# A change to a kernel

A Trainium2 kernel in Tile. Each change is traced through the code before it is run; then its result is given, and at the end why.

## The inputs

From the reference program:

~~~python
D_MODEL = 1024
BATCH = 1
SEQ = 256
DEPTH = 2
GRID_W = 64
CTX_LEN = 256
HEAD_DIM = 64
ROPE_THETA = 10000.0
RMS_EPS = 1e-6
LN_EPS = 1e-5
NEG_INF = -1e30
Q_BLOCK = 128
MLA_HEADS = 4
MLA_Q_LORA = 256
MLA_KV_LORA = 128
MLA_NOPE = 64
MLA_ROPE = 32
MLA_V = 64
GQA_Q_HEADS = 4
GQA_KV_HEADS = 2
WINDOW = 128
W_BLOCK = 128
S5_CHANNELS = 256
S5_GROUP = 16
S5_GROUPS = S5_CHANNELS // S5_GROUP
S5_STATE = 64
S5_DT_MIN = 1e-3
S5_DT_MAX = 1e-1
GMLP_WIDTH = 256
GMLP_CHUNK = 128
GMLP_GROUPS = 4
GMLP_GROUP_DIM = GMLP_WIDTH // GMLP_GROUPS
N_BRANCH = 4
BRANCH_WIDTH = 256
D_FF = 2816
MACARON_WEIGHT = 0.5
N_MOD = 9
MOD_CTX_LAST = 5
SEG_WIDTHS = (MLA_KV_LORA, MLA_ROPE, GQA_KV_HEADS * HEAD_DIM, GQA_KV_HEADS * HEAD_DIM, S5_CHANNELS, MLA_Q_LORA, GQA_Q_HEADS * HEAD_DIM, 2 * GMLP_WIDTH, N_BRANCH * D_MODEL)
N_CTX_SEGS = 5
kernel_name = 'hybrid_prefix_dit_trunk'
F32 = jnp.float32
_first_inputs = setup_inputs
_narrow_inputs = setup_inputs
~~~

The reference program's inputs, by name, type and shape:

~~~text
x: float32 [1, 256, 1024]
c: float32 [1, 1024]
ctx: float32 [1, 256, 1024]
c_ctx: float32 [1024]
w_ada: float32 [2, 1024, 9216]
b_ada: float32 [2, 9216]
norm_pre: float32 [2, 3, 1024]
norm_post: float32 [2, 3, 1024]
w_ffn_in: float32 [2, 2, 1024, 5632]
w_ffn_out: float32 [2, 2, 2816, 1024]
w_in: float32 [2, 1024, 5792]
mla_q_norm: float32 [2, 256]
mla_w_uq: float32 [2, 256, 384]
mla_kv_norm: float32 [2, 128]
mla_w_ukv: float32 [2, 128, 512]
gqa_sink: float32 [2, 4]
s5_lam_re: float32 [2, 2, 16, 64]
s5_lam_im: float32 [2, 2, 16, 64]
s5_log_dt: float32 [2, 2, 16]
s5_b_re: float32 [2, 2, 16, 64, 16]
s5_b_im: float32 [2, 2, 16, 64, 16]
s5_c_re: float32 [2, 2, 16, 16, 64]
s5_c_im: float32 [2, 2, 16, 16, 64]
s5_d: float32 [2, 256]
s5_w_glu: float32 [2, 256, 512]
s5_b_glu: float32 [2, 512]
gmlp_norm: float32 [2, 256]
gmlp_w_s: float32 [2, 4, 128, 128]
gmlp_b_s: float32 [2, 4, 128]
w_branch: float32 [2, 4, 256, 1024]
w_out: float32 [2, 1024, 1024]
~~~

## The kernel

This version passes the check below. Parts that the changes do not touch are left out, as marked.

~~~python
import math
from contextlib import ExitStack
from itertools import zip_longest
from types import SimpleNamespace
import concourse.bass as bass
from concourse import mybir
F32 = mybir.dt.float32
F32R = mybir.dt.float32r
I32 = mybir.dt.int32
AF = mybir.ActivationFunctionType
OP = mybir.AluOpType
PSUM = bass.MemoryType.PSUM
P = 128
D = 1024
DFF = 2816
# ... lines 16 to 59 left out
    ps = pool.tile(sh, F32, tag="s_ps", name="s_ps")
# ... lines 61 to 98 left out
class _Any:
# ... lines 100 to 109 left out
class Ring:
    def __init__(self, K, tag, raw_elems, sub_elems, nraw, nsub, log):
        self.K, self.tag, self.re, self.se, self.nraw, self.nsub = K, tag, raw_elems, sub_elems, nraw, nsub
        self.raws, self.subs, self.uses = log
        self.at, self.raw_dst, self.slots = {}, {}, []
        self.n_raw = self.n_sub = self.loaded = self.done = 0
        self.tiles, self.parts, self.dst, self.placed = {}, {}, {}, set()
        self.pool = self.eng = None
    def raw(self, view, a, b):
        if self.K.rec:
            self.raws.append((view, a, b))
            self.uses.append(0)
        self.n_raw += 1
        return self.n_raw - 1
    def pump(self):
        nc = self.K.nc
        while self.loaded < len(self.raws):
            t = self.raw_dst.pop(self.loaded, None)
            if t is None:
                if len(self.slots) == self.nraw:
                    if self.uses[self.slots[0]]:
                        break
                    self.slots.pop(0)
                self.slots.append(self.loaded)
                t = self.pool.tile([P, self.re], F32, tag=self.tag + "raw", name=self.tag + "raw", bufs=self.nraw)
            view, a, b = self.raws[self.loaded]
            r = t[:, :a * b].rearrange("p (a b) -> p a b", a=a)
            nc.sync.dma_start(r, view)
            self.tiles[self.loaded], self.at[self.loaded] = r, self.K.clock
            self.loaded += 1
    def tile(self, h):
        if self.K.rec:
            self.uses[h] += 1
            return _Any()
        self.pump()
        return self.tiles[h]
    def used(self, h):
        if not self.K.rec:
            self.uses[h] -= 1
            self.pump()
    def ahead(self, n):
        if self.K.rec:
            return
        K = self.K
        while self.done < len(self.subs):
# ... lines 155 to 161 left out
            self.pump()
            if h >= self.loaded or (self.done > self.n_sub and K.clock < self.at[h] + 5.0):
                break
            r = fn(self.tiles[h])
# ... lines 166 to 172 left out
            if K.hi_eng is None:
                K.nc.scalar.activation(h3, r, AF.Copy)
# ... lines 175 to 180 left out
        self.pump()
# ... lines 182 to 188 left out
    def sub(self, h, fn, a, b, la=None):
        if self.K.rec:
            self.subs.append((h, fn, a, b))
# ... lines 192 to 197 left out
class Task:
    def __init__(self, gen, wake):
        self.gen, self.wake, self.done = gen, wake, False
# ... lines 201 to 205 left out
def add_task(K, gen, delay=0.0):
    t = Task(gen, K.clock + delay)
    K.tasks.append(t)
    return t
# ... lines 210 to 216 left out
def finish(K, t):
    while not t.done:
        t.step(K.clock)
def rstd(K, out, x, n):
    v = K.nc.vector
    sq = K.sm.tile([P, 8], F32, tag="rq", name="rq")[:, :n]
    t = K.sm.tile([P, 8], F32, tag="rt", name="rt")[:, :n]
# ... lines 224 to 228 left out
def mm3(K, out, ahi, alo, bhi, blo, first, last):
    mm = K.nc.tensor.matmul
    mm(out, ahi, bhi, start=first, stop=False)
    mm(out, ahi, blo, start=False, stop=False)
    mm(out, alo, bhi, start=False, stop=last)
def transpose(K, out, x):
    n = x.shape[0]
    K.nc.tensor.transpose(out, x, K.ident[:n, :n])
def mm_tile(K):
    return K.ps_mm.tile([P, 512], F32, tag="mm", name="mm")
def aux_tile(K):
    return K.ps_aux.tile([P, 512], F32, tag="aux", name="aux")
def t2k(K, name="t2k"):
    return K.tp.tile([P, 512], F32, tag="t2k", name=name)
# ... lines 243 to 250 stand in the diff
            l, c, k = self.chunks[self.loaded]
            self.K.nc.sync.dma_start(self.places[self.loaded % len(self.places)],
                                     self.K.w_ada[l, P * k:P * k + 2 * P, D * c:D * c + D].rearrange("(i p) c -> p i c", p=P))
            self.loaded += 1
    def run(self, every, bank=aux_tile):
# ... lines 256 to 263 stand in the diff
        for k in range(0, 8, 2):
            w = self.places[self.n % len(self.places)]
            for i in range(2):
                for b in range(2):
                    o = 64 * i + 32 * b
                    nc.tensor.matmul(ps[o:o + 32, :], self.K.sc[:, k + i, :], w[:, i, 512 * b:512 * b + 512], start=k == 0, stop=k == 6,
                                     tile_position=(0, o))
            self.n += 1
            self.pump()
            yield self.every[self.n % 2]
        ev = t2k(self.K, "ev")
        nc.scalar.activation(ev, ps, AF.Copy)
        return ev
    def norm(self, l, s):
        K, nc, v = self.K, self.K.nc, self.K.nc.vector
        for j in range(2):
            ev = yield from self.sums()
            if j == 0:
                A, B = (K.sm.tile([P, 8, 2], F32, tag=t, name=t, bufs=2) for t in ("mA", "mB"))
            yield 6.5
            pt = self.bank(K)
            for k in range(4):
                transpose(K, pt[:, P * k:P * k + P], ev[:, P * k:P * k + P])
            p5 = pt.rearrange("p (k i b r) -> p k i b r", k=4, i=2, b=2)
            bb = K.bT[:, l, 24 * s + 8 * j:24 * s + 8 * j + 8].rearrange("p (b k) -> p k b", b=2)
            o = (B, A)[j].rearrange("p (b k) s -> p k b s", b=2)
            v.tensor_tensor(out=o, in0=p5[:, :, 0, :, 0:2], in1=bb.unsqueeze(3).to_broadcast([P, 4, 2, 2]), op=OP.add)
# ... lines 291 to 315 stand in the diff
        K.nc.gpsimd.dma_start(G[:, st, :], K.gd[l, s][st:st + 1].rearrange("o q c -> o (q c)").to_broadcast([P, D]))
def square_sum(K, src, acc):
    jk = K.sm.tile([P, 512], F32, tag="jk", name="jk", bufs=1)
    K.nc.scalar.activation(jk[:, :src.shape[-1]], src, AF.Square, scale=1.0 / 32.0, accum_out=acc)
class PreNorm:
    def __init__(self, K, l, s):
        self.K, self.l, self.s = K, l, s
        self.hi = K.hp.tile([P, 8, 512], F32R, tag="hThi", name="hThi")
        self.lo = K.hp.tile([P, 8, 512], F32R, tag="hTlo", name="hTlo")
        self.ss, self.rst, self.xs, self.pts = {}, {}, {}, {}
    def square(self, t, h):
        K = self.K
        st = t // 2
        if st not in self.ss:
            self.ss[st] = K.sm.tile([P, 2, 2], F32, tag="pn_ss", name="pn_ss", bufs=2)
        if not K.rec:
            square_sum(K, K.x[:, t, 512 * h:512 * h + 512], self.ss[st][:, t % 2, h:h + 1])
    def stats(self, st):
        K = self.K
        ss = self.ss[st]
        rs = K.sm.tile([P, 2], F32, tag="pn_rs", name="pn_rs", bufs=2)
        rst = K.sm.tile([P, 2], F32, tag="pn_rst", name="pn_rst", bufs=2)
        K.nc.vector.scalar_tensor_tensor(out=rs, in0=ss[:, :, 0], scalar=RMS_EPS, in1=ss[:, :, 1], op0=OP.add, op1=OP.add)
        rstd(K, rst, rs, 2)
        self.rst[st] = rst
    def scale(self, st, h):
        K = self.K
        for t in range(2):
            xs = t2k(K, "xs")
            K.nc.vector.tensor_scalar(out=xs, in0=K.x[:, 2 * st + t, 512 * h:512 * h + 512], scalar1=self.rst[st][:, t:t + 1],
                                      scalar2=None, op0=OP.mult)
            self.xs[h, t] = xs
    def transpose(self, st, h, bank=aux_tile):
        K = self.K
        pts = [bank(K) for _ in range(2)]
        for b in range(4):
            for t in range(2):
                o = 256 * (b % 2) + P * t
                transpose(K, pts[b // 2][:, o:o + P], self.xs[h, t][:, P * b:P * b + P])
        self.pts[h] = pts
    def modulate(self, st, h, los=None, dve=()):
        K, nc = self.K, self.K.nc
        los = los or (nc.vector, nc.vector)
        A, B = K.AB[self.l, self.s]
        for bp in range(2):
            h32 = t2k(K, "h32")
            b0 = 4 * h + 2 * bp
            for k in range(2):
                o, p = h32[:, 256 * k:256 * k + 256], self.pts[h][bp][:, 256 * k:256 * k + 256]
                a, b = A[:, b0 + k, st:st + 1], B[:, b0 + k, st:st + 1]
                if bp in dve:
                    nc.vector.tensor_scalar(out=o, in0=p, scalar1=a, scalar2=b, op0=OP.mult, op1=OP.add)
                else:
                    nc.scalar.activation(o, p, AF.Identity, scale=a, bias=b)
            hv = h32.rearrange("p (k c) -> p k c", k=2)
            oh = self.hi[:, b0:b0 + 2, 256 * st:256 * st + 256]
            nc.vector.tensor_copy(oh, hv)
            los[bp].tensor_tensor(out=self.lo[:, b0:b0 + 2, 256 * st:256 * st + 256], in0=hv, in1=oh.bitcast(F32), op=OP.subtract)
def natural_out(K, y1, lhi, llo, nk, wview, tiles, G, nxt, hold, free):
    nc = K.nc
    v = nc.vector
    ss = K.sm.tile([P, 4, 2], F32, tag="po_ss", name="po_ss", bufs=1)
    rw = K.sm.tile([P, 8], F32, tag="po_rst", name="po_rst", bufs=1)
# ... lines 379 to 381 left out
    while k < nk:
# ... lines 383 to 398 left out
    def first(t):
        square_sum(K, pss[t], ss[:, t, 1:2])
        z1[t] = t2k(K, "z1")
        v.tensor_tensor(out=z1[t], in0=pss[t], in1=G[:, t // 2, 512:1024], op=OP.mult)
    def update(ts):
        a, n = ts[0], len(ts)
        rs = K.sm.tile([P, 2], F32, tag="po_rs", name="po_rs")[:, :n]
        v.scalar_tensor_tensor(out=rs, in0=ss[:, a:a + n, 0], scalar=RMS_EPS, in1=ss[:, a:a + n, 1], op0=OP.add, op1=OP.add)
        rstd(K, r[:, a:a + n], rs, n)
        for t in ts:
            for h, z in ((1, z1[t]), (0, y1[:, t, :])):
# ... lines 410 to 413 left out
                elif nxt is None:
                    nc.sync.dma_start(K.out[0, P * t:P * t + P, 512 * h:512 * h + 512], xv)
    pn = None
# ... lines 417 to 419 left out
    for h in range(2):
        pss = {t: mm_tile(K) for t in tiles}
        nh = len(hold) if h == 1 and hold and len(tiles) > 2 else min(3 + h * len(hold), n)
        for i in range(n - nh):
            s = piece(i, h, None if h == 1 and hold else min(K.W.nsub - 1, n - 1 - i))
            for t in tiles:
                part(pss[t], s, t)
        if h == 0:
            subs = [piece(i, h, n - 1 - i) for i in range(n - nh, n)]
            for t in tiles:
                for j, s in enumerate(subs):
                    part(pss[t], s, t)
                    if t == tiles[-1]:
                        K.W.ahead(j)
                square_sum(K, pss[t], ss[:, t, 0:1])
                v.tensor_tensor(out=y1[:, t, :], in0=pss[t], in1=G[:, t // 2, 0:512], op=OP.mult)
            nc.scalar.activation(warm, K.ident[:, 0:1], AF.Sqrt)
            continue
        if nxt is not None:
            pn = nxt()
        lo_eng = K.lo_eng
        if len(tiles) == 2:
# ... lines 442 to 444 left out
            for t in tiles:
# ... lines 446 to 449 left out
                first(t)
                update([t])
            if pn is not None:
                pn.stats(0)
                for q in range(2):
                    pn.scale(0, q)
# ... lines 456 to 458 left out
        else:
            subs = []
            for i in range(n - nh, n):
                subs.append(piece(i, h, min(K.W.nsub - 1, n - 1 - i)))
                part(pss[0], subs[-1], 0)
            K.lo_eng = nc.gpsimd
            first(0)
# ... lines 466 to 468 left out
            first(1)
# ... lines 470 to 472 left out
            pn.scale(0, 0)
            pn.scale(0, 1)
# ... lines 475 to 477 left out
            first(2)
# ... lines 479 to 487 left out
            first(3)
            update([3])
            pn.stats(1)
        K.lo_eng, K.hi_eng = lo_eng, None
    return pn
def ctx_norm(K, pn):
    for h in range(2):
        pn.scale(1, h)
        pn.transpose(1, h)
    for h in range(2):
        pn.modulate(1, h, (K.nc.vector, K.nc.gpsimd))
class FfnPools:
    def __init__(self, K, l, f, nt, prep):
        self.es, self.pstack = ExitStack(), ExitStack()
        N = P * nt
        self.gp = self.es.enter_context(K.tc.tile_pool(name=f"fg{l}{f}", bufs=1))
        self.pa = self.es.enter_context(K.tc.tile_pool(name=f"hidA{l}{f}", bufs=1))
        self.hidden = lambda dt: [self.pa.tile([P, 11, N], dt, tag=f"ha{k}", name=f"ha{k}") for k in range(2)]
        self.ptask = None
        if prep:
            pp = self.pstack.enter_context(K.tc.tile_pool(name=f"prep{l}", bufs=1))
# ... lines 509 to 515 stand in the diff
    w_in, w_out = K.w_ffn_in[l, f], K.w_ffn_out[l, f]
    hi, lo = pn.hi, pn.lo
    if pools is None:
        pools = FfnPools(K, l, f, nt, prep)
    gp, ha, ptask, pstack = pools.gp, pools.hidden(F32R), pools.ptask, pools.pstack
# ... lines 521 to 527 stand in the diff
            for b in range(8):
                if b == 4 and half_way is not None:
                    half_way()
                mm3(K, ps[:, c0:c1], whi[:, b, :], wlo[:, b, :], hi[:, b, c0:c1], lo[:, b, c0:c1], b == 0, b == 7)
                if (b == 3 and c1 - c0 == 512) or b == 7:
                    tick(K, 2.6)
        early = []
        n_early = 3 if nt == 4 else 0
        sas = []
        blocks = [(c, part, n) for c in range(11) for part in range(2) for n in range(2)]
        def evacuate(c, part, n, ps):
            if part == 0:
                sa = t2k(K, "sa")
                nc.scalar.activation(sa[:, :N], ps[:, :N], AF.Silu)
                sas.append(sa)
# ... lines 543 to 546 left out
            nc.scalar.activation(hh, g[:, :N], AF.Copy)
            nc.vector.tensor_tensor(out=hid(1, 2 * c + n), in0=g[:, :N], in1=hh.bitcast(F32), op=OP.subtract)
        for i, (c, part, n) in enumerate(blocks):
# ... lines 550 to 555 left out
            if n == 0:
                c0 = part * DFF + 256 * c
                r = K.W.raw(w_in[:, c0:c0 + 256].rearrange("(b p) c -> p b c", p=P), 8, 256)
            sub = K.W.sub(r, lambda x, n=n: x[:, :, P * n:P * n + P], 8, P, la=K.W.nsub - 1 - i if i < n_early else None)
            ps = mm_tile(K)
            if i >= n_early:
                mm_block(ps, sub, 0, N)
                evacuate(c, part, n, ps)
                continue
            mm_block(ps, sub, 0, 256, (lambda: ctx_norm(K, pn)) if i == n_early - 1 else None)
            early.append((ps, sub))
            if i == n_early - 1:
                for j, (ps, sub) in enumerate(early):
                    mm_block(ps, sub, 256, 512)
                    K.W.ahead(j)
# ... lines 571 to 577 stand in the diff
                           [(ha[0][:, 2 * j:2 * j + 2, :], ha[1][:, 2 * j:2 * j + 2, :]) for j in range(5)] if nt == 4 else [], False)
def mix(K, l, pn, last, nxt):
    nc = K.nc
    v = nc.vector
    w_in = K.w_in[l]
    hi, lo = pn.hi, pn.lo
    ntq = 2 if last else 4
    Tq = P * ntq
    es = ExitStack()
    enter = es.enter_context
    mp = enter(K.tc.tile_pool(name=f"mix{l}", bufs=1))
# ... lines 589 to 595 left out
    nc.gpsimd.dma_start(gb, K.gmlp_norm[l:l + 1, :].to_broadcast([P, 256]))
# ... lines 597 to 607 left out
    class Proj:
        def __init__(self, col0, ncol, step, out):
            self.col0, self.ncol, self.step, self.out = col0, ncol, step, out
            self.pss, self.subs = {}, {}
        def piece(self, i, la=None):
            st = self.step
            if i % 2 == 0:
                self.r = K.W.raw(w_in[P * st * i:P * st * (i + 2), self.col0:self.col0 + self.ncol].rearrange("(b p) c -> p b c", p=P), 2 * st, self.ncol)
            q = st * (i % 2)
            self.subs[i] = K.W.sub(self.r, lambda x: x[:, q:q + st, :], st, self.ncol, la=la)
# ... lines 618 to 628 left out
        def run(self, tiles, first=0):
            for i in range(first, 8 // self.step):
                self.piece(i)
                for t in tiles:
                    self.part(t, i)
    stack = ExitStack()
    sp5 = stack.enter_context(K.tc.tile_pool(name=f"s5r{l}", bufs=1))
    un = sp5.tile([P, 4, 256], F32, tag="r_un", name="un")
    A = sp5.tile([64, 8, 256], F32, tag="r_A", name="r_A")
    def u_out(t, p):
        v.tensor_copy(un[:, t, :], p)
        c = 16 * ((t + 2) % 4)
        nc.scalar.dma_start(A[c:c + 16], un[:, t, :])
    pu = Proj(416, 256, 4, u_out)
    pb = Proj(0, 416, 2, lambda t, p: nc.scalar.activation(nB[:, t, :], p, AF.Copy))
# ... lines 644 to 656 left out
    def s5_all():
        out = yield from s5_run(K, l, sp5, A, K.tab[l], K.r8d[l], not last)
        yield from s5_glu(K, l, sp5, *out, Tq, new_branch)
    s5t = add_task(K, s5_all(), 2.0)
    pb.run(range(4), 1)
    Proj(672, 512, 2, lambda t, p: nc.scalar.activation(nC[:, t, :], p, AF.Copy)).run(range(ntq))
    zg = mp.tile([P, ntq, 512], F32, tag="zg", name="zg")
    Proj(1184, 512, 2, lambda t, p: nc.scalar.activation(zg[:, t, :], p, AF.Gelu_apprx_tanh)).run(range(ntq))
# ... lines 665 to 669 left out
    Wb = Ring(K, "b", 512, 512, 4 if last else 2, 2, K.blog[l])
    Wb.pool, Wb.eng = mp2, v
    K.lo_eng = nc.gpsimd
    def branches():
        st, sg = ExitStack(), ExitStack()
        if last:
            p = st.enter_context(K.tc.tile_pool(name=f"mla{l}", bufs=1))
            w = mla_load(K, l, p)
        pg = sg.enter_context(K.tc.tile_pool(name=f"gm{l}", bufs=1))
        yield from gmlp(K, l, pg, w3, gb, bs, zg, ntq, new_branch)
        ready.add(3)
        sg.close()
        if not last:
            p = st.enter_context(K.tc.tile_pool(name=f"mla{l}", bufs=1))
            w = mla_load(K, l, p)
        yield from mla(K, l, p, *w, nB, nC, ntq, new_branch)
        ready.add(0)
        st.close()
        if last:
            mo.extend(merged_parts())
        while 2 not in merged:
            yield 2.6
        st = ExitStack()
        p = st.enter_context(K.tc.tile_pool(name=f"gqa{l}", bufs=1))
        yield from gqa(K, l, p, nB, nC, ntq, new_branch)
        ready.add(1)
        st.close()
    def merged_parts():
        fp = enter(K.tc.tile_pool(name=f"mo{l}", bufs=1))
        return [fp.tile([P, 8, Tq], dt, tag=t, name=t) for t, dt in (("mhi", F32R), ("mlo", F32R)) + ((("gates", F32),) if last else ())]
    mo = []
    bt = add_task(K, branches(), 0.0)
    def gate(i, d, out):
        if d % 2 == 0:
            c0 = 1696 + D * i + 128 * d
            gate.r = K.W.raw(w_in[:, c0:c0 + 256].rearrange("(b p) c -> p b c", p=P), 8, 256)
        whi, wlo = K.W.sub(gate.r, lambda x: x[:, :, P * (d % 2):P * (d % 2) + P], 8, P)
        ps = mm_tile(K)
        for b in range(8):
            mm3(K, ps[:, :Tq], whi[:, b, :], wlo[:, b, :], hi[:, b, :Tq], lo[:, b, :Tq], b == 0, b == 7)
            if b in (3, 7):
                tick(K, 2.6 * Tq / 512)
        nc.scalar.activation(out, ps[:, :Tq], AF.Tanh, scale=0.5)
# ... lines 713 to 725 left out
    def merge(i, first, mh=None, gates=None):
        while i not in ready:
            bt.step(K.clock)
        for d in range(8):
            branch_piece(i, d)
            if gates is None:
                sg = t2k(K, "sg")[:, :Tq]
                gate(i, d, sg)
# ... lines 734 to 737 left out
            if first:
# ... lines 739 to 747 left out
    def parts(d, mhi, mlo):
        m = mrg[:, d, :]
        nc.scalar.activation(mhi[:, d, :], m, AF.Copy, scale=0.5)
# ... lines 751 to 755 left out
    if last:
        for d in range(8):
            gate(1, d, mo[2][:, d, :])
# ... lines 759 to 762 left out
    G = mp.tile([P, ntq // 2, 1024], F32, tag="nC", name="G")
    load_gate(K, l, 1, G, ntq // 2)
    if last:
# ... lines 766 to 768 left out
        whold = tuple(wh.tile([P, 2, 512], F32R, tag=f"h{k}", name="whh") for k in range(2))
    K.lo_eng = v
    merge(1, False, (mhi, mlo), gates[0] if last else None)
# ... lines 772 to 774 left out
    hold = [whold] if last else []
    if not last:
        for j in range(2):
            hold.append(tuple(mp.tile([P, 2, 512], F32R, tag=t, name="wo" + t, bufs=2) for t in ("brhi", "brlo")))
        m4 = mp2.tile([P, 4, 2, 512], F32R, tag="mrg", name="wom")
        hold += [(m4[:, 2 * j], m4[:, 2 * j + 1]) for j in range(2)]
    r = natural_out(K, y1, lambda k: mhi[:, k, :], lambda k: mlo[:, k, :], 8, wv, range(ntq), G, nxt, hold, True)
    es.close()
    return r
class Carve:
    def __init__(self, pool, tags, n):
        self.big = [pool.tile([P, n], F32, tag=t, name="carve") for t in tags]
        self.n, self.at, self.cut = n, [0] * len(tags), {}
    def tile(self, shape, dt, tag, name=None, bufs=1):
        n = math.prod(shape[1:])
        if (tag, n) not in self.cut:
            i = next(i for i, a in enumerate(self.at) if a + n <= self.n)
            self.cut[tag, n] = self.big[i][:, self.at[i]:self.at[i] + n]
            self.at[i] += n
        t = self.cut[tag, n]
        if len(shape) == 3:
            t = t.rearrange("p (a b) -> p a b", a=shape[1])
        elif len(shape) == 4:
            t = t.rearrange("p (a b c) -> p a b c", a=shape[1], b=shape[2])
        return t if dt == F32 else t.bitcast(dt)
def s5_discretize(K, pool, sd):
# ... lines 801 to 810 left out
        for k, src in ((0, K.s5_lam_re), (1, K.s5_lam_im)):
# ... lines 812 to 815 left out
    pt = aux_tile(K)
# ... lines 817 to 835 left out
    for _ in zip_longest(exp_exact(nc, small, fl(mag), fl(arg[:, 0]), 2 * G2), sincos(nc, small, fl(co), fl(si), fl(arg[:, 1]), 2 * G2)):
# ... lines 837 to 900 left out
def s5_prep(K, l, pool, tab, loads=None):
# ... lines 902 to 920 left out
    C = T([P, 2, 16, 16], "p_C")
    v.tensor_copy(C.rearrange("p k g h -> p (k g h)"), pc)
    yield 2.5
    B = T([P, 2, 16, 16], "p_B")
# ... lines 925 to 1001 left out
def s5_run(K, l, pool, A, tab, r8d, need_ctx):
# ... lines 1003 to 1080 left out
        py = aux_tile(K)
# ... lines 1082 to 1091 left out
    for qg in range(4):
        S = chunk_states(qg)
        if prev is not None:
            readout(*prev)
            nxt = qg + 1 if need_ctx else qg + 2
# ... lines 1097 to 1117 left out
def to_branch(K, nat, ntq, hi, lo):
    nc = K.nc
    n = P * ntq
    for k in range(2):
        pt = aux_tile(K)
# ... lines 1123 to 1138 left out
        ps = []
# ... lines 1140 to 1151 left out
def gmlp(K, l, pool, w3, gb, bs, zg, ntq, new_branch):
# ... lines 1153 to 1155 left out
    st = K.sm.tile([P, 4, 6], F32, tag="ln_st", name="ln_st", bufs=1)
# ... lines 1157 to 1169 left out
    pt = aux_tile(K)
# ... lines 1171 to 1187 left out
def attend(K, pool, ntq, order, score, vf, scale, out, mask=None, sink=None):
    nc = K.nc
    v = nc.vector
    sm = K.sm
# ... lines 1192 to 1194 left out
    for i in range(len(units) + 3):
        if 2 <= i < len(units) + 2:
# ... lines 1197 to 1199 left out
            pt = aux_tile(K)
# ... lines 1201 to 1205 left out
        if i >= 3:
            t, h, k = units[i - 3]
            nk = keys(t)
            if k % 2 == 0:
                po[t, k // 2] = aux_tile(K)
# ... lines 1211 to 1216 left out
        if i < len(units):
            t, h, k = units[i]
            nk = keys(t)
            ps = aux_tile(K)
# ... lines 1221 to 1224 left out
            mx = sm.tile([P, 1], F32, tag="at_mx", name="at_mx")
            nm = sm.tile([P, 1], F32, tag="at_nm", name="at_nm")
            den = sm.tile([P, 1], F32, tag="at_dn", name="at_dn")
            rd = sm.tile([P, 1], F32, tag="at_rd", name="at_rd")
            v.tensor_reduce(out=mx, in_=ps[:, :nk], axis=mybir.AxisListType.X, op=OP.max)
            if sink is None:
                v.tensor_scalar(out=nm, in0=mx, scalar1=-scale, scalar2=None, op0=OP.mult)
            else:
                v.tensor_scalar(out=mx, in0=mx, scalar1=scale, scalar2=sink[:, h:h + 1], op0=OP.mult, op1=OP.max)
                v.tensor_scalar(out=nm, in0=mx, scalar1=-1.0, scalar2=None, op0=OP.mult)
            a = pool.tile([P, 512], F32, tag="at_p", name="at_p", bufs=3)
            nc.scalar.activation(a[:, :nk], ps[:, :nk], AF.Exp, scale=scale, bias=nm, accum_out=den)
            if sink is not None:
                ex = sm.tile([P, 1], F32, tag="at_es", name="at_es")
# ... lines 1239 to 1244 left out
def mla_load(K, l, pool):
    T = lambda sh, tag, bufs=1: pool.tile(sh, F32, tag=tag, name=tag, bufs=bufs)
# ... lines 1247 to 1257 left out
def mla(K, l, pool, wkv, wq, gk, rm, nB, nC, ntq, new_branch):
# ... lines 1259 to 1261 left out
    T = lambda sh, tag, bufs=1: pool.tile(sh, F32, tag=tag, name=tag, bufs=bufs)
# ... lines 1263 to 1265 left out
    ss = K.sm.tile([P, 8], F32, tag="ml_ss", name="ml_ss", bufs=1)
    rs = K.sm.tile([P, 8], F32, tag="ml_rs", name="ml_rs", bufs=1)
    n = 4 + ntq
    for t in range(4):
        jk = K.sm.tile([P, 512], F32, tag="jk", name="jk", bufs=1)
        nc.scalar.activation(jk[:, :P], nB[:, t, 0:P], AF.Square, scale=P ** -0.5, accum_out=ss[:, t:t + 1])
    for t in range(ntq):
        jk = K.sm.tile([P, 512], F32, tag="jk", name="jk", bufs=1)
        nc.scalar.activation(jk[:, :256], nC[:, t, 0:256], AF.Square, scale=1.0 / 16.0, accum_out=ss[:, 4 + t:5 + t])
    yield 3.0
    pk = aux_tile(K)
    for t in range(4):
        transpose(K, pk[:96, P * t:P * t + P], nB[:, t, 64:160])
    pks = aux_tile(K)
    for t in range(2):
        nc.tensor.matmul(pks[64:96, P * t:P * t + P], ksw[:, t].rearrange("p a b c -> p (a b c)"), K.ident, start=True, stop=True,
                         tile_position=(0, 64))
# ... lines 1283 to 1293 left out
    v.tensor_tensor(out=KT[64:96, :, 0:256], in0=tr[64:96, 0:1].to_broadcast([32, 4, 256]), in1=tr[64:96, 1:2].to_broadcast([32, 4, 256]), op=OP.add)
    nc.scalar.activation(KT[64:96, :, 256:512], pk[64:96, None, 256:512].to_broadcast([32, 4, 256]), AF.Copy)
# ... lines 1296 to 1302 left out
    pt = aux_tile(K)
    for t in range(4):
        transpose(K, pt[:, P * t:P * t + P], nB[:, t, 0:P])
    v.tensor_scalar(out=kvT, in0=pt, scalar1=gk[:, 0:1], scalar2=None, op0=OP.mult)
    qlT = [T([P, 512], "at_p", 3) for _ in range(2)]
    for k in range(2):
        pt = aux_tile(K)
        for t in range(ntq):
            transpose(K, pt[:, P * t:P * t + P], nC[:, t, P * k:P * k + P])
        nc.scalar.activation(qlT[k][:, :Tq], pt[:, :Tq], AF.Copy, scale=gk[:, 1 + k:2 + k])
    yield 2.0
    wk3 = wkv.rearrange("p (h c) -> p h c", h=4)
    for hp in range(2):
        pn = aux_tile(K)
        for e in range(2):
            nc.tensor.matmul(pn[64 * e:64 * e + 64, :], wk3[:, 2 * hp + e, 0:64], kvT, start=True, stop=True, tile_position=(0, 64 * e))
        nc.scalar.activation(KT[0:64, 2 * hp, :], pn[0:64, :], AF.Copy)
# ... lines 1320 to 1322 left out
    for tp in range(2):
        pv = aux_tile(K)
# ... lines 1325 to 1327 left out
        nc.scalar.activation(V[:, 2 * tp:2 * tp + 2].rearrange("p t h c -> p (t h c)"), pv, AF.Copy)
    yield 1.0
    for hp in range(2):
        pn = aux_tile(K)
        for k in range(2):
            for e in range(2):
                nc.tensor.matmul(pn[64 * e:64 * e + 64, :Tq], wq[:, k, 2 * hp + e, 0:64], qlT[k][:, :Tq], start=k == 0, stop=k == 1,
                                 tile_position=(0, 64 * e))
        nc.scalar.activation(QT[0:64, 2 * hp, :], pn[0:64, :Tq], AF.Copy)
        v.tensor_copy(QT[0:64, 2 * hp + 1, :], pn[64:128, :Tq])
    yield 1.0
    pe = aux_tile(K)
    pes = aux_tile(K)
    for k in range(2):
        for h in range(4):
            nc.tensor.matmul(pe[32 * h:32 * h + 32, :Tq], wq[:, k, h, 64:96], qlT[k][:, :Tq], start=k == 0, stop=k == 1,
                             tile_position=(0, 32 * h))
    for k in range(2):
        for h in range(4):
            nc.tensor.matmul(pes[32 * h:32 * h + 32, :256], wqs[:, k, h].rearrange("p a b c -> p (a b c)"), qlT[k][:, :256],
                             start=k == 0, stop=k == 1, tile_position=(0, 32 * h))
# ... lines 1349 to 1351 left out
    for h in range(4):
        v.tensor_tensor(out=QT[64:96, h, 0:256], in0=tq[32 * h:32 * h + 32, 0], in1=tq[32 * h:32 * h + 32, 1], op=OP.add)
        if ntq > 2:
            nc.scalar.activation(QT[64:96, h, 256:512], pe[32 * h:32 * h + 32, 256:512], AF.Copy)
# ... lines 1356 to 1359 left out
    yield from attend(K, pool, ntq, (0, 1, 2, 3), score, lambda t, h, kb: V[:, (0 if t < 2 else 2) + kb, h, :], 96.0 ** -0.5,
# ... lines 1361 to 1364 left out
    K.nc.vector.tensor_tensor(out=lo[:, pair, P * t:P * t + P], in0=p, in1=o.bitcast(F32), op=OP.subtract)
def gqa(K, l, pool, nB, nC, ntq, new_branch):
    nc = K.nc
    v = nc.vector
    T = lambda sh, tag, bufs=1: pool.tile(sh, F32, tag=tag, name=tag, bufs=bufs)
# ... lines 1370 to 1375 left out
    dq.dma_start(sk, K.gqa_sink[l:l + 1, :].to_broadcast([P, 4]))
    yield 2.0
    for src, n in ((nC[:, 0:2, 256:512], 256), (nB[:, 0:2, 160:288], P)):
        tm = T([P, 2, 256], "g_tm")
        for t in range(2):
            sx = src[:, t].rearrange("p (a b c) -> p a b c", b=2, c=16)
# ... lines 1382 to 1385 left out
        v.tensor_tensor(out=src, in0=src, in1=rg[:, :, 0, :n], op=OP.mult)
        v.tensor_tensor(out=src, in0=src, in1=tm[:, :, :n], op=OP.add)
# ... lines 1388 to 1393 left out
    pk = aux_tile(K)
# ... lines 1395 to 1399 left out
    for g in range(2):
        pq = aux_tile(K)
        for t in range(ntq):
            transpose(K, pq[:, P * t:P * t + P], gqs[:, t, P * g:P * g + P])
        nc.scalar.activation(gqT[:, g, :], pq[:, :P * ntq], AF.Copy)
    yield 1.5
    hi, lo = new_branch(1)
    def score(t, h, ps):
        rows = slice(64 * (h // 2), 64 * (h // 2) + 64)
        nc.tensor.matmul(ps, gqT[rows, h % 2, P * t:P * t + P], gkT[rows, (0 if t < 2 else 256):512], start=True, stop=True)
# ... lines 1410 to 1412 left out
    yield from attend(K, pool, ntq, (0, 1, 2, 3), score, vf, 0.125, lambda t, pair, p: put_branch(K, hi, lo, t, pair, p), mk, sk)
_PARAMS = ['x', 'c', 'ctx', 'c_ctx', 'w_ada', 'b_ada', 'norm_pre', 'norm_post', 'w_ffn_in', 'w_ffn_out', 'w_in',
# ... lines 1415 to 1417 left out
_CONSTS = ['ident', 'masks', 'rope_g', 'rope_m']
def trace(K, nc, tc, rec):
    K.nc, K.tc, K.rec = nc, tc, rec
    K.AB, K.gd, K.tab, K.r8d = {}, {}, {}, {}
    K.clock, K.tasks = 0.0, []
    K.lo_eng, K.hi_eng = nc.vector, None
    with ExitStack() as es:
# ... lines 1425 to 1427 left out
        K.W = Ring(K, "w", 2048, 1024, 2, 3, K.wlog)
        K.W.pool = pool("w", 2)
        K.hp = pool("h", 1)
        K.tp = pool("t2k", 5)
        K.sm = pool("sm", 2)
        K.ps_mm = pool("psm", 4, space=PSUM)
        K.ps_aux = pool("psa", 4, space=PSUM)
        K.dr = pool("dr", 1, space=bass.MemoryType.DRAM)
        K.sd = K.dr.tile([P, 32, 32], F32, tag="sd", name="sd")
        for l in range(2):
            K.tab[l] = K.dr.tile([P, 16, 768], F32, tag=f"tab{l}", name=f"tab{l}")
            K.r8d[l] = K.dr.tile([P, 16], F32, tag=f"r8d{l}", name=f"r8d{l}")
# ... lines 1440 to 1446 stand in the diff
        nc.scalar.dma_start(K.ident, K.ident_d)
        rows = t2k(K, "rows")
        nc.scalar.dma_start(rows[0:8, 0:P], K.c_in[0].rearrange("(b p) -> b p", p=P))
        nc.scalar.dma_start(rows[8:16, 0:P], K.cc_in.rearrange("(b p) -> b p", p=P))
        nc.scalar.dma_start(rows[0:48, P:2 * P], K.norm_pre.rearrange("l s (b p) -> (l s b) p", p=P))
        nc.scalar.dma_start(rows[0:72, 2 * P:3 * P], K.b_ada[0].rearrange("(b p) -> b p", p=P))
        nc.scalar.dma_start(rows[0:72, 3 * P:4 * P], K.b_ada[1].rearrange("(b p) -> b p", p=P))
        nc.scalar.dma_start(K.x[:, 0:2, :], K.x_in[0].rearrange("(t p) d -> p t d", p=P))
        pt = aux_tile(K)
# ... lines 1456 to 1464 stand in the diff
        transpose(K, pt[:, 120:192], rows[0:72, 3 * P:4 * P])
        nc.vector.tensor_copy(K.npT.rearrange("p l s b -> p (l s b)"), pt[:, 0:48])
        nc.vector.tensor_copy(K.bT.rearrange("p l b -> p (l b)"), pt[:, 48:192])
        for l in range(2):
            b3 = K.bT[:, l].rearrange("p (s j b) -> p s j b", s=3, j=3)[:, :, 1]
            nc.vector.tensor_scalar(out=b3, in0=b3, scalar1=1.0, scalar2=None, op0=OP.add)
        pn = PreNorm(K, 0, 0)
# ... lines 1472 to 1478 stand in the diff
                    for h in range(2):
                        pn.square(t, h)
                pn.stats(0)
                for h in range(2):
                    pn.scale(0, h)
            if i == 2:
                for h in range(2):
                    pn.transpose(0, h, mm_tile if h else aux_tile)
            for _ in range((1, 1, 1, 1, 2, 2, 0, 0, 0)[min(i, 8)]):
                pools.ptask.step(0.0)
        K.W.ahead(0)
        nc.sync.dma_start(K.x[:, 2:4, :], K.ctx_in[0].rearrange("(t p) d -> p t d", p=P))
        pools.loads.append(s5_load(K, 0, pools.prep, nc.sync, nc.sync))
        K.clock = 5.0
        for h in range(2):
            pn.modulate(0, h, (nc.gpsimd, nc.vector), (1,))
            K.W.ahead(1 + h)
        for t in range(2, 4):
            for h in range(2):
                pn.square(t, h)
        pn.stats(1)
# ... lines 1500 to 1516 stand in the diff
    for n, a in zip(_PARAMS + _CONSTS, args[:-1]):
        setattr(K, ren.get(n, n), a)
    K.out = args[-1]
    K.wlog, K.blog = ([], [], []), {l: ([], [], []) for l in range(2)}
    trace(K, _Any(), _Any(), True)
    trace(K, tc.nc, tc, False)
def _rope(dim, copies):
    import numpy as np
    half = dim // 2
    inv = (np.float32(10000.0) ** (-np.arange(0, half, 2, dtype=np.float32) / np.float32(half))).astype(np.float32)
    pos = np.arange(256)
    row, col = (pos // 64).astype(np.float32), (pos % 64).astype(np.float32)
    cs, sn = [], []
    for p in (row, col):
        a = (p[:, None] * inv[None, :]).astype(np.float32).astype(np.float64)
        cs += [np.cos(a), np.cos(a)]
        sn += [-np.sin(a), np.sin(a)]
    cs, sn = np.concatenate(cs, 1), np.concatenate(sn, 1)
    return np.stack([np.tile(cs, (1, copies)), np.tile(sn, (1, copies))], 0).astype(np.float32)
def _consts():
    import numpy as np
    k = np.arange(128)
    m = np.zeros((128, 2, 128), np.float32)
    m[:, 0, :] = np.where(k[None, :] <= k[:, None], 0.0, -1e30)
    m[:, 1, :] = np.where(k[None, :] >= k[:, None], 0.0, -1e30)
    g = _rope(64, 4).reshape(2, 2, 128, 256).transpose(2, 1, 0, 3)
    r = _rope(32, 4).transpose(2, 0, 1)
    return {'ident': np.eye(128, dtype=np.float32), 'masks': m,
            'rope_g': np.ascontiguousarray(g), 'rope_m': np.ascontiguousarray(r)}
_INS = _PARAMS + _CONSTS
_OUTS = [((1, 256, 1024), 'float32')]
def kernel(**inputs):
# ... lines 1549 to 1551 left out
    from concourse import mybir as _mybir
    from concourse.bass_utils import run_bass_kernel_spmd as _run
# ... lines 1554 to 1556 left out
    for name in _INS:
        a = _np.ascontiguousarray(inputs[name])
        arrays[f"in_{name}_dram"] = a
        args.append(nc.dram_tensor(f"in_{name}_dram", a.shape, _mybir.dt.from_np(a.dtype), kind="ExternalInput").ap())
    for i, (shape, dtype) in enumerate(_OUTS):
        dt = _mybir.dt.from_np(_np.dtype(dtype))
        args.append(nc.dram_tensor(f"out_{i}_dram", shape, dt, kind="ExternalOutput").ap())
# ... lines 1564 to 1567 left out
~~~

## The check

Each version is built for the chip and then run in the instruction-level simulator with its race detector on. The run must end, and the outputs must be finite and agree with the reference within bounds. A version can fail by a data race, a semaphore race, a deadlock, NaN or inf, wrong values, a read of memory that it has not written, or a refusal by the build. The simulator fills memory that was never written with NaN and refuses most reads of bytes that still belong to an earlier tile. Tile gives a tile its slot at its first write; tiles of one tag take their slots in the order in which the code first writes them, while other ready work may be reordered; a deadlock over slots is found when the kernel is built.

## Change 1, to the kernel above

~~~diff
--- before.py
+++ after.py
@@ -243,8 +243,7 @@
 class Ada:
     def __init__(self, K, places, jobs):
         self.K, self.places, self.jobs = K, places, jobs
-        self.chunks = [(l, c, k) for l, s, kind, _ in jobs
-                       for c in ((3 * s, 3 * s + 1) if kind == "norm" else (3 * s + 2,)) for k in range(0, 8, 2)]
+        self.chunks = [(l, c, k) for l, s in jobs for c in (3 * s, 3 * s + 1) for k in range(0, 8, 2)]
         self.loaded = self.n = 0
     def pump(self):
         while self.loaded < min(self.n + len(self.places), len(self.chunks)):
@@ -256,8 +255,8 @@
         self.every, self.bank = every, bank
         self.pump()
         yield every[0]
-        for l, s, kind, weight in self.jobs:
-            yield from (self.norm(l, s) if kind == "norm" else self.gate(l, s, weight))
+        for l, s in self.jobs:
+            yield from self.norm(l, s)
     def sums(self):
         nc = self.K.nc
         ps = self.bank(self.K)
@@ -291,25 +290,91 @@
             v.tensor_tensor(out=o, in0=p5[:, :, 1, :, 0:2], in1=o, op=OP.add)
         v.tensor_tensor(out=A, in0=A, in1=K.npT[:, l, s, :].unsqueeze(2).to_broadcast([P, 8, 2]), op=OP.mult)
         K.AB[l, s] = (A, B)
-    def gate(self, l, s, weight):
-        K, nc, v, q = self.K, self.K.nc, self.K.nc.vector, self.K.nc.gpsimd
+class AdaSum:
+    def __init__(self, K, places, acc, jobs):
+        self.K, self.places, self.acc, self.jobs = K, places, acc, jobs
+        self.chunks = [(l, 3 * s + ("shift", "scale", "gate").index(kind), k, b) for l, s, kind, *_ in jobs for k in range(8) for b in range(2)]
+        self.loaded = self.n = 0
+    def pump(self):
+        while self.loaded < min(self.n + len(self.places), len(self.chunks)):
+            l, c, k, b = self.chunks[self.loaded]
+            c0 = D * c + 512 * b
+            self.K.nc.sync.dma_start(self.places[self.loaded % len(self.places)], self.K.w_ada[l, P * k:P * k + P, c0:c0 + 512])
+            self.loaded += 1
+    def run(self, every):
+        nc = self.K.nc
+        self.pump()
+        yield 6.0
+        for l, s, kind, weight, ns in self.jobs:
+            for k in range(8):
+                for b in range(2):
+                    w = self.places[self.n % len(self.places)]
+                    a = [self.acc[:, st, 512 * b:512 * b + 512] for st in range(2)]
+                    f = [self.K.sc[:, k, st:st + 1] for st in range(2)]
+                    if k == 0:
+                        nc.vector.tensor_scalar(out=a[0], in0=w, scalar1=f[0], scalar2=None, op0=OP.mult)
+                    else:
+                        nc.vector.scalar_tensor_tensor(out=a[0], in0=w, scalar=f[0], in1=a[0], op0=OP.mult, op1=OP.add)
+                    if ns > 1:
+                        nc.scalar.activation(w if k else a[1], w, AF.Copy, scale=f[1])
+                        if k:
+                            nc.gpsimd.tensor_tensor(out=a[1], in0=a[1], in1=w, op=OP.add)
+                    self.n += 1
+                    self.pump()
+                    if k == 7 and b == 1 and kind == "gate":
+                        rows = self.rows(l, s, ns)
+                    yield every
+            yield 2.5
+            if kind == "gate":
+                yield from self.gate(l, s, weight, ns, *rows)
+            else:
+                yield from self.norm(l, s, kind, ns)
+    def total(self, ns):
+        ps = aux_tile(self.K)
+        for st in range(ns):
+            for b in range(2):
+                o = 64 * st + 32 * b
+                self.K.nc.tensor.matmul(ps[o:o + 32, :], self.K.ones[:, 0:32], self.acc[:, st, 512 * b:512 * b + 512], start=True, stop=True,
+                                        tile_position=(0, o))
+        return ps
+    def norm(self, l, s, kind, ns):
+        K, nc, v = self.K, self.K.nc, self.K.nc.vector
+        j = 0 if kind == "shift" else 1
+        ps = self.total(ns)
+        ev = t2k(K, "ev")
+        nc.scalar.activation(ev[:64 * ns], ps[:64 * ns], AF.Copy)
+        if j == 0:
+            K.AB[l, s] = tuple(K.sm.tile([P, 8, 2], F32, tag=t, name=t, bufs=2) for t in ("mA", "mB"))
+        A, B = K.AB[l, s]
+        yield 2.5
+        pt = aux_tile(K)
+        for k in range(4):
+            transpose(K, pt[:, P * k:P * k + 64 * ns], ev[:64 * ns, P * k:P * k + P])
+        p5 = pt.rearrange("p (k s b r) -> p k b s r", k=4, s=2, b=2)[:, :, :, 0:ns, 0]
+        bb = K.bT[:, l, 24 * s + 8 * j:24 * s + 8 * j + 8].rearrange("p (b k) -> p k b", b=2)
+        o = (B, A)[j].rearrange("p (b k) s -> p k b s", b=2)[:, :, :, 0:ns]
+        v.tensor_tensor(out=o, in0=p5, in1=bb.unsqueeze(3).to_broadcast([P, 4, 2, ns]), op=OP.add)
+        if j:
+            v.tensor_tensor(out=A[:, :, 0:ns], in0=A[:, :, 0:ns], in1=K.npT[:, l, s, :].unsqueeze(2).to_broadcast([P, 8, ns]), op=OP.mult)
+    def rows(self, l, s, ns):
+        K = self.K
         c0 = (3 * s + 2) * D
-        ev = yield from self.sums()
-        bp = t2k(K, "bp")
-        v.memset(bp, 0.0)
-        for st in range(2):
-            nc.sync.dma_start(bp[st:st + 97:32, 0:256], K.b_ada[l, c0:c0 + D].rearrange("(q c) -> q c", q=4))
-            nc.sync.dma_start(bp[st:st + 97:32, 256:512], K.norm_post[l, s].rearrange("(q c) -> q c", q=4))
-        yield 8.0
-        pt = self.bank(K)
-        for k in range(4):
-            nc.tensor.matmul(pt[32 * k:32 * k + 32, 0:256], K.sel[:, k // 2, :], ev[:, 256 * (k % 2):256 * (k % 2) + 256], start=True, stop=True,
-                             tile_position=(0, 32 * k))
-        v.tensor_tensor(out=ev[:, :256], in0=pt[:, :256], in1=bp[:, 0:256], op=OP.add)
-        v.scalar_tensor_tensor(out=ev[:, :256], in0=ev[:, :256], scalar=weight, in1=bp[:, 256:512], op0=OP.mult, op1=OP.mult)
-        gd = K.dr.tile([2, 4, 256], F32, tag=f"gd{l}{s}", name=f"gd{l}{s}")
-        for st in range(2):
-            q.dma_start(gd[st], ev[st:st + 97:32, :256])
+        ba, np_ = t2k(K, "ba"), t2k(K, "np")
+        for t, src in ((ba, K.b_ada[l, c0:c0 + D]), (np_, K.norm_post[l, s])):
+            K.nc.gpsimd.memset(t, 0.0)
+            for st in range(ns):
+                K.nc.sync.dma_start(t[64 * st:64 * st + 33:32, :], src.rearrange("(b c) -> b c", b=2))
+        return ba, np_
+    def gate(self, l, s, weight, ns, ba, np_):
+        K, v, q = self.K, self.K.nc.vector, self.K.nc.gpsimd
+        ps = self.total(ns)
+        yield 1.5
+        n = 64 * ns
+        v.tensor_tensor(out=ba[:n], in0=ps[:n], in1=ba[:n], op=OP.add)
+        v.scalar_tensor_tensor(out=ba[:n], in0=ba[:n], scalar=weight, in1=np_[:n], op0=OP.mult, op1=OP.mult)
+        gd = K.dr.tile([2, 2, 512], F32, tag=f"gd{l}{s}", name=f"gd{l}{s}")
+        for st in range(ns):
+            q.dma_start(gd[st], ba[64 * st:64 * st + 33:32, :])
         K.gd[l, s] = gd
 def load_gate(K, l, s, G, ns=2):
     for st in range(ns):
@@ -509,7 +574,7 @@
             self.loads = []
             self.prep = pp
             self.ptask = add_task(K, s5_prep(K, l, pp, K.tab[l], self.loads))
-def ffn(K, l, s, f, pn, tiles, nxt, jobs, every=(5.0, 7.6), pools=None, prep=False):
+def ffn(K, l, s, f, pn, tiles, nxt, jobs, every=1.6, pools=None, prep=False, first=()):
     nc = K.nc
     nt = len(tiles)
     N = P * nt
@@ -521,7 +586,11 @@
     with pools.es as es:
         hb = None
         big = [gp.tile([P, 2, 1024], F32, tag=t, name="ada" + t) for t in ("G", "y1")]
-        ada = add_task(K, Ada(K, big, jobs).run(every), 5.0)
+        def modulation():
+            if first:
+                yield from Ada(K, big, first).run((5.0, 7.6))
+            yield from AdaSum(K, [big[0][:, j // 2, 512 * (j % 2):512 * (j % 2) + 512] for j in range(4)], big[1], jobs).run(every)
+        ada = add_task(K, modulation(), 5.0)
         hid = lambda k, n: (ha[k][:, n, :] if n < 11 else hb[k][:, n - 11, :])
         def mm_block(ps, sub, c0, c1, half_way=None):
             whi, wlo = sub
@@ -571,7 +640,7 @@
                     evacuate(*blocks[j], ps)
         finish(K, ada)
         G = gp.tile([P, 2, 1024], F32, tag="G", name="G")
-        load_gate(K, l, s, G)
+        load_gate(K, l, s, G, nt // 2)
         y1 = gp.tile([P, 4, 512], F32, tag="y1", name="y1")
         wv = lambda k0, n, h: w_out[P * k0:P * k0 + P * n, 512 * h:512 * h + 512].rearrange("(b p) c -> p b c", p=P)
         return natural_out(K, y1, lambda k: hid(0, k), lambda k: hid(1, k), 22, wv, tiles, G, nxt,
@@ -1440,7 +1509,7 @@
         C = lambda sh, n: cp.tile(sh, F32, tag=n, name=n)
         K.ident = C([P, P], "ident")
         K.sc = C([P, 8, 32], "sc")
-        K.sel = C([P, 2, 32], "sel")
+        K.ones = C([P, 64], "ones")
         K.npT = C([P, 2, 3, 8], "npT")
         K.bT = C([P, 2, 72], "bT")
         K.x = C([P, 4, 1024], "x")
@@ -1456,9 +1525,7 @@
         transpose(K, pt[:, 0:16], rows[0:16, 0:P])
         nc.vector.memset(K.sc, 0.0)
         nc.scalar.activation(K.sc[:, :, 0:2], pt[:, 0:16].rearrange("p (s b) -> p b s", s=2), AF.Silu)
-        nc.vector.memset(K.sel, 0.0)
-        id4 = K.ident.rearrange("p (a b r) -> p a b r", a=2, b=2)
-        nc.vector.tensor_tensor(out=K.sel[:, :, 0:2], in0=id4[:, 0, :, 0:2], in1=id4[:, 1, :, 0:2], op=OP.add)
+        nc.vector.memset(K.ones, 1.0)
         pt = aux_tile(K)
         transpose(K, pt[:, 0:48], rows[0:48, P:2 * P])
         transpose(K, pt[:, 48:120], rows[0:72, 2 * P:3 * P])
@@ -1472,7 +1539,7 @@
         pools = FfnPools(K, 0, 0, 4, True)
         K.tasks.clear()
         ada = Ada(K, [h[:, 4 * j:4 * j + 4, :].rearrange("p (i a) b -> p i (a b)", i=2) for h in pools.hidden(F32) for j in range(2)],
-                  [(0, 0, "norm", None)])
+                  [(0, 0)])
         for i, _ in enumerate(ada.run((0.0, 0.0), mm_tile)):
             if i == 0:
                 for t in range(2):
@@ -1500,17 +1567,21 @@
         K.tasks.append(pools.ptask)
         for l in range(2):
             last = l == 1
-            jobs = [(0, 0, "gate", 0.5), (0, 1, "norm", None), (0, 1, "gate", 1.0)] if l == 0 else []
-            jobs.append((l, 2, "norm", None))
+            norm = lambda a, b, ns: [(a, b, "shift", None, ns), (a, b, "scale", None, ns)]
             if last:
-                jobs.append((l, 2, "gate", 0.5))
-            pn = ffn(K, l, 0, 0, pn, range(4), lambda: PreNorm(K, l, 1), jobs, (7.6, 7.6) if last else (5.0, 7.6), pools, True)
+                jobs, first, every = [*norm(1, 2, 1), (1, 2, "gate", 0.5, 1)], (), 3.2
+            else:
+                jobs, first, every = [(0, 0, "gate", 0.5, 2), (0, 1, "gate", 1.0, 2), *norm(0, 2, 2)], ((0, 1),), 1.6
+            pn = ffn(K, l, 0, 0, pn, range(4), lambda: PreNorm(K, l, 1), jobs, every, pools, True, first)
             pools = None
             pn = mix(K, l, pn, last, lambda: PreNorm(K, l, 2))
             if last:
                 ffn(K, l, 2, 1, pn, range(2), None, [])
             else:
-                pn = ffn(K, l, 2, 1, pn, range(4), lambda: PreNorm(K, l + 1, 0), [(l, 2, "gate", 0.5)] + [(l + 1, i, *j) for i, w in ((0, 0.5), (1, 1.0)) for j in (("norm", None), ("gate", w))])
+                jobs = [(l, 2, "gate", 0.5, 2)]
+                for i, w in ((0, 0.5), (1, 1.0)):
+                    jobs += [*norm(l + 1, i, 2), (l + 1, i, "gate", w, 2 - i)]
+                pn = ffn(K, l, 2, 1, pn, range(4), lambda: PreNorm(K, l + 1, 0), jobs)
 def trunk(tc, *args):
     K = SimpleNamespace()
     ren = {'x': 'x_in', 'c': 'c_in', 'ctx': 'ctx_in', 'c_ctx': 'cc_in', 'ident': 'ident_d'}
~~~

### Trace

1. Hunks in order.
   - `Ada`: jobs become `(l, s)`, norm only, and `gate` is removed.
   - New `AdaSum`: `places` are four [P,512] slices and `acc` is [P,2,1024]. It sums on VectorE, ScalarE and GpSimd, uses aux PSUM banks, `t2k` tiles `ev`/`ba`/`np`, sm tags `mA`/`mB`, and DRAM `gd` as [2,2,512].
   - `ffn`: new default `every=1.6`, `first`, a `modulation()` generator, and `load_gate(..., nt // 2)`.
   - Constants: `sel` [P,2,32] becomes `ones` [P,64], the same 256 bytes, written by `memset(K.ones, 1.0)`.
   - `trace`: new job lists.

2. Do tuples and signatures fit? `self.jobs` unpacks five fields. `norm(a, b, ns)` gives five, and gates such as `(1, 2, "gate", 0.5, 1)` give five. `chunks` takes `l, s, kind, *_`. The call `ffn(..., jobs, every, pools, True, first)` matches `every, pools, prep, first`. `Ada` gets `[(0, 0)]` and `((0, 1),)`, and its `every` is a pair in both calls, while `AdaSum` yields a scalar. The number of yields in the first `Ada` is unchanged, so the `enumerate` prologue keeps its alignment.

3. Do chunks meet consumption? Per job the order is k outer, b inner: 16 chunks, consumed in the same nesting. Trip 0: `pump` loads chunks 0..3 into slices 0..3; chunk 0 is k=0, b=0. After it `n`=1 and chunk 4 goes into slice 0. Middle: chunk 19 (second job, k=1, b=1) lands in slice 3 and is read at `n % 4`=3. At the last chunk the bound `len(self.chunks)` stops the loads. The slices `[:, j // 2, 512 * (j % 2):...]` are disjoint and [P,512].

4. Can a refill overwrite a weight still in use? VectorE reads `w`, ScalarE rewrites `w` in place for k>0, GpSimd adds it, and then `self.pump()` issues the DMA. All of these are accesses to tile `big[0]` traced in that order, so Tile's WAR and RAW waits order them across engines. The in-place rewrite comes after VectorE's read in the text and is ordered likewise. No unordered pair remains.

5. Arithmetic of the sum. For k=0, `a[0]` is written by `tensor_scalar` and `a[1]` by `activation(... a[1] ...)`, so `acc` is initialised before it accumulates. `f[st]` is `sc[:, k, st]`, and columns 0:2 hold the SiLU of both conditions. The weight rows are 128k..128k+127, matching `sc` block k. With ns=1 `acc[:,1]` is unwritten, and `total(1)` reads only st=0. A [P,1] scale on `AF.Copy` already occurs in `mla`.

6. `first` runs `Ada` over both `big` tiles, then `AdaSum` uses `big[1]` as `acc`. Could a late `Ada` load hit `acc`? (0,1) has 8 chunks, all consumed before the generator ends, and the tile's dependency tracking orders the last matmul reads before the `tensor_scalar` write.

7. `total`: each matmul is [128x32] by [128x512] fp32 into partitions o..o+31, with o = 0, 32, 64, 96: one 2 KiB bank, four quadrants. `start=True` clears bits only over the bank and the quadrants written, as the Trainium skill's PSUM page has it, so the four groups do not disturb each other. All 64·ns rows are written, and readers take `ps[:n]` or `ps[:64 * ns]`. The next job's k=0 write to `acc` is traced after these matmuls, so it waits for them.

8. `norm` layout. `ev` row 64s+32b+r, column 128k+p transposes to `pt[p, 128k+64s+32b+r]`. The view `(k s b r)` with s=2, b=2 leaves r=32; index 0 and `p k b s` give [P,4,2,ns]. Channel 512b+128k+p is block 4b+k, which is `"p (b k) s -> p k b s"`. `bb` has the same order. j=0 goes to `B`, j=1 to `A`; the bias tensor's +1 for the scale part is already added in `trace`, and then `npT` multiplies. For ns=1 the transpose writes 64 columns per k and only s=0 is read.

9. Is an unwritten column of `A`/`B` read? ns=1 norms occur only for (1,2), whose `PreNorm` follows `mix` with ntq=2 tiles, and that path uses stats and scale of 0. The final `ffn` has two tiles and `n_early`=0, so no `ctx_norm`. (1,1) norm has ns=2, as context is still projected there.

10. Slots of `mA`/`mB`, two each. Order: (0,0), (0,1), (0,2), (1,0), (1,1), (1,2). (0,2) needs (0,0) released. Its last reader is `ctx_norm` at block 2, and its write comes after 8 `Ada` chunks and 32 `AdaSum` chunks. In layer 1, (1,2) first writes after about 5+6+16·3.2 µs of clock, while `ctx_norm` is reached after the early half blocks, a small number of 2.6 ticks. (1,1) replaces (0,2) late in that ffn, past its `ctx_norm`. No cycle.

11. `t2k` has five slots. `rows` holds `ba` and `np` until `gate`; the removed gate held `ev` and `bp`, also two. Beside them the block loop can hold two `sa`. The lines of `evacuate` that make the product are left out; one further tile would give five, which fits. The `ev` of `norm` is never alive with `ba`, as jobs are sequential.

12. `gate` data. `memset` covers all of `ba` and `np_`, then DMAs place [2,512] on partitions 64st and 64st+32 (`64:97:32` stays below 128). Row 64st+32b of `total` is the sum for half b, so bias and norm weight align. Only one input is PSUM. `gd[st]` is [2,512], and flattening `q c` gives 1024.

13. Which `gd` rows are read? (1,1): `2 - i`=1, and `mix` loads `ntq // 2`=1. (1,2): ns=1, `nt // 2`=1. All others are 2 and 2. No unwritten DRAM row is read, and the unwritten half of `G` belongs to tiles that do not run.

14. Engine rules: GpSimd touches only SBUF (`acc`, `w`, `ba`, `np_`). VectorE SBUF inputs all start at partition 0. PSUM evacuations are fp32. The aux bank held by `gate` spans one yield, and there are four banks. The empty job list of the last `ffn` yields once and ends, leaving `big` unwritten and unread.

15. Forecast: no fault found. The riskiest access is GpSimd's add into `acc[:, 1]` from a slice that ScalarE rewrites and DMA refills; it is closed by the trace order ending in `self.pump()` with Tile's tile dependencies. The residual risk is slot pressure in `t2k` with unseen tasks. The version should pass.

Verdict before the run: it passes the check (chance of passing: 87 in 100).

### Result

The version passed the check. It also gave the right result on a Trainium2 chip.

## Why change 1 passed

A near version produced NaN or inf:

~~~text
NonfiniteError: gd12_12377 has 131072 nan elements, 100%
~~~

From that version to this one:

~~~diff
--- before.py
+++ after.py
@@ -641,5 +641,5 @@
         finish(K, ada)
         G = gp.tile([P, 2, 1024], F32, tag="G", name="G")
-        load_gate(K, l, s, G)
+        load_gate(K, l, s, G, nt // 2)
         y1 = gp.tile([P, 4, 512], F32, tag="y1", name="y1")
         wv = lambda k0, n, h: w_out[P * k0:P * k0 + P * n, 512 * h:512 * h + 512].rearrange("(b p) c -> p b c", p=P)
~~~

The easiest place to break is the gate buffer `gd` for `(1, 2)`. The change adds `ns`, and `(1, 2, "gate", 0.5, 1)` has one stream, so `for st in range(ns)` writes only `gd[0]` of the `[2, 2, 512]` DRAM tile.

`load_gate` defaults to `ns=2` and broadcasts each `gd[st]` to `[P, D]`. What keeps it right is `load_gate(K, l, s, G, nt // 2)`: the last `ffn` runs `range(2)`, so `nt // 2` is 1 and only the written row is read. Both matching calls hold: `(1, 1)` gets `2 - i` = 1, and `mix` already passes `ntq // 2` = 1.

The near version had `load_gate(K, l, s, G)`. Its message names `gd12` with 131072 NaN elements, 100%: 128 × 1024, exactly one row broadcast to `[P, D]`, which is row 1, never written. In the kernel before the change the default was safe, because the old `gate` wrote `gd[st]` for both streams.

The deciding rule is the check's: memory never written holds NaN. The near fault is seen in its message; that no tile of `range(2)` would use that half of `G` follows from `G[:, t // 2, ...]`.

The trace in hindsight. The forecast was right. Step 13 decided it: it pairs every `ns` with the row count of the matching load, the very line the near version lacked.

Step 10 is false in a count: (0,2)'s write "comes after 8 `Ada` chunks and 32 `AdaSum` chunks". The two gates take 32, and the shift job's own 16 come before its `norm`, so `mB` is first written after 48 and `mA` after 64. It also sums "about 5+6+16·3.2", 62.2, leaving out the two `yield 2.5`, which make 67.2. Both errors make the slot margin look smaller than it is.

Step 11 rested on left-out lines of `evacuate`. The pass settles that doubt over `t2k` slots, and the one in step 10 over `mA`/`mB`.

To carry over. When a change makes a producer write only some rows of a buffer, list every reader of it, including those that rely on a default count, and match each reader's rows to the rows written for that same layer and stage.
